# Transformer block: differential attention, gated convolution, merged output projection, post-norm residual

A Trainium2 kernel in Tile, and a series of changes to it. Each change is traced through the code, then its result is given.

The kernel normalises `x`, transposes it into `hT`, and multiplies it by weights split on chip; each operand of `product` is a high and a low F32R part, so it issues three matmuls per contraction step. A loop over four `p` values runs two differential-attention heads, two gated-convolution blocks, and the projections for the next `p`, with results parked in DRAM tiles such as `o_dram` and `cv_dram`. After the attention pool closes, `bpool` takes its space for the gating, layer-norm, merge and output stages. Weights stream through `wpool` in the sequence given by `order`, prefetched by `weight`. Tile derives all semaphores from reads and writes of tiles, gives each tile a slot of its tag at its first write, and orders the instructions when the context is left.

## The inputs

The reference program's inputs, by name, type and shape:

~~~text
x: float32 [1, 1024, 1024]
positions: int32 [1, 1024]
g_pre: float32 [1, 1024]
w_in: float32 [1, 1024, 9216]
conv_w: float32 [1, 31, 1, 1024]
conv_b: float32 [1, 1024]
ln_g: float32 [1, 1024]
ln_b: float32 [1, 1024]
w_conv_proj: float32 [1, 1024, 1024]
lambda_q1: float32 [1, 64]
lambda_k1: float32 [1, 64]
lambda_q2: float32 [1, 64]
lambda_k2: float32 [1, 64]
g_subln: float32 [1, 128]
w_attn_proj: float32 [1, 1024, 1024]
w_out: float32 [1, 1024, 1024]
g_post: float32 [1, 1024]
~~~

## The kernel

This version passes the check below.

~~~python
import math
from contextlib import ExitStack
import numpy as np
import concourse.bass as bass
import concourse.tile as tile
from concourse import bass_utils, mybir
from concourse.masks import make_identity
from concourse._compat import with_exitstack
F32 = mybir.dt.float32
F32R = mybir.dt.float32r
I32 = mybir.dt.int32
AF = mybir.ActivationFunctionType
ALU = mybir.AluOpType
AX = mybir.AxisListType
PSUM = bass.MemoryType.PSUM
DRAM = bass.MemoryType.DRAM
P = 128
D = 1024
T = 1024
NT = T // P
H = 8
HD = 64
ROPE = 16
CHUNK = 64
TAPS = 31
PAD = TAPS - 1
EPS = 1e-6
THETA = 500000.0
LAMBDA_INIT = 0.8 - 0.6 * math.exp(-0.3 * 1)
NEG = -1e30
HALF = 512
OFF_A, OFF_B, OFF_GA, OFF_Q, OFF_K, OFF_V, OFF_GB, OFF_MA, OFF_MB = (
    0, 1024, 2048, 3072, 4096, 5120, 6144, 7168, 8192)
def weight_blocks():
    blocks = []
    for p in range(4):
        maps = [(2 * p + i // 2, i % 2) for i in range(4)]
        q0 = [OFF_Q + h * P + m * HD for h, m in maps]
        k0 = [OFF_K + h * P + m * HD for h, m in maps]
        rope = [b + half * 8 + j for half in range(2) for j in range(8) for b in q0 + k0]
        rest = [b + d for b in q0 + k0 for d in range(ROPE, HD)]
        blocks.append((("qk", p, 0), rope, range(8)))
        for n in range(3):
            blocks.append((("qk", p, n + 1), rest[n * P:(n + 1) * P], range(8)))
        cols = list(range(OFF_V + p * 256, OFF_V + (p + 1) * 256))
        blocks.append((("v", p, 0), cols, range(0, 4)))
        blocks.append((("v", p, 1), cols, range(4, 8)))
    for name, off in (("a", OFF_A), ("b", OFF_B), ("ga", OFF_GA), ("gb", OFF_GB),
                      ("ma", OFF_MA), ("mb", OFF_MB)):
        for i in range(8):
            blocks.append(((name, i), list(range(off + i * P, off + (i + 1) * P)), range(8)))
    return blocks
@with_exitstack
def block_kernel(ctx, tc, x, positions, vecs, conv_w, lambdas, g_subln, g_post,
                 w_in, w_cp, w_ap, w_out, out):
    nc = tc.nc
    sb = lambda name, bufs=1: ctx.enter_context(tc.tile_pool(name=name, bufs=bufs))
    const = sb("const")
    hpool = sb("hpool", 16)
    wpool = sb("wpool", 2)
    half = sb("half", 6)
    tmp_pool = sb("tiny", 4)
    upool = sb("upool", 2)
    cpool = sb("cpool", 1)
    dram = ctx.enter_context(tc.tile_pool(name="dram", bufs=1, space=DRAM))
    ps = ctx.enter_context(tc.tile_pool(name="ps", bufs=2, space=PSUM))
    def low(n):
        return tc.high_priority(offset=-n)
    def psum_g():
        return ps.tile([P, HALF], F32, name="ps_g", tag="g", bufs=2)
    def psum_s():
        return ps.tile([P, 2, HALF], F32, name="ps_s", tag="s", bufs=2)
    def halftile(name="hf", tag="hf", bufs=4):
        return half.tile([P, HALF], F32, name=name, tag=tag, bufs=bufs)
    def sidetile(name):
        return halftile(name, "ha", 4)
    apool_cm = tc.tile_pool(name="attn", bufs=1)
    apool = apool_cm.__enter__()
    blk = [P, D]
    xt = []
    for t in range(NT):
        xx = apool.tile(blk, F32, name="xt", **(dict(tag="Q", bufs=4) if t < 4 else dict(tag="v", bufs=4)))
        nc.sync.dma_start(out=xx, in_=x[t * P:(t + 1) * P, :])
        xt.append(xx)
    ident = const.tile([P, P], F32, name="ident")
    make_identity(nc, ident)
    ones_d = const.tile([P, P], F32, name="ones_d")
    nc.vector.memset(ones_d, 1.0 / D)
    ones_e = const.tile([P, P], F32, name="ones_e")
    nc.vector.memset(ones_e, 1.0 / P)
    vec = const.tile([P, 4, 8], F32, name="vec")
    cw = const.tile([P, 8, TAPS], F32, name="cw")
    gsub = const.tile([P, 1], F32, name="gsub")
    lamv = const.tile([P, 4, HD], F32, name="lamv")
    posi = apool.tile(blk, I32, name="posi", tag="wtH", bufs=2)
    nc.sync.dma_start(out=vec, in_=vecs)
    def load_small():
        nc.sync.dma_start(out=posi, in_=positions.broadcast_to([P, T]))
        nc.sync.dma_start(out=cw, in_=conv_w)
        nc.sync.dma_start(out=gsub, in_=g_subln)
        nc.sync.dma_start(out=lamv, in_=lambdas.broadcast_to([P, 4 * HD]).rearrange("p (a b) -> p a b", a=4))
    epst = const.tile([P, 1], F32, name="epst")
    nc.vector.memset(epst, EPS)
    def rsqrt_small(v, r):
        shp = [v.shape[0], v.shape[1]]
        q = tmp_pool.tile(shp, F32, name="rq", bufs=2)
        nc.vector.reciprocal(out=q, in_=v)
        y = tmp_pool.tile(shp, F32, name="ry", bufs=2)
        nc.scalar.activation(out=y, in_=q, func=AF.Sqrt)
        nc.vector.tensor_tensor(out=q, in0=y, in1=y, op=ALU.mult)
        nc.vector.tensor_tensor(out=q, in0=q, in1=v, op=ALU.mult)
        nc.vector.tensor_scalar(out=q, in0=q, scalar1=-0.5, scalar2=1.5, op0=ALU.mult, op1=ALU.add)
        nc.vector.tensor_tensor(out=r, in0=y, in1=q, op=ALU.mult)
    wsrc = {}
    for i, (key, _, _) in enumerate(weight_blocks()):
        wsrc[key] = w_in[i]
    for i in range(8):
        wsrc[("ap", i)] = w_ap[i]
        wsrc[("cp", i)] = w_cp[i]
    order = []
    order += [("qk", 0, n) for n in range(4)] + [("v", 0, 0), ("v", 0, 1)]
    for p in range(4):
        order += [("b", 2 * p), ("a", 2 * p)]
        if p < 3:
            order += [("qk", p + 1, n) for n in range(4)]
        order += [("b", 2 * p + 1), ("a", 2 * p + 1)]
        if p < 3:
            order += [("v", p + 1, 0), ("v", p + 1, 1)]
    order += [("ma", i) for i in range(8)]
    order += [("gb", i) for i in range(8)]
    for i in range(8):
        order += [("mb", i), ("ap", i)]
    order += [("ga", i) for i in range(8)]
    order += [("cp", i) for i in range(8)]
    loaded = {}
    nextw = [0]
    AHEAD = 3
    def split(src, wH, wL, eng=None):
        raw = wpool.tile(blk, F32, name="wraw", tag="wr", bufs=1)
        nc.sync.dma_start(out=raw, in_=src)
        nc.scalar.copy(out=wH, in_=raw)
        (eng or nc.gpsimd).tensor_tensor(out=wL, in0=raw, in1=wH.bitcast(F32), op=ALU.subtract)
    def load_weight():
        if nextw[0] >= len(order):
            return
        key = order[nextw[0]]
        nextw[0] += 1
        wL = wpool.tile(blk, F32R, name="wL", tag="wL", bufs=3)
        wH = wpool.tile(blk, F32R, name="wH", tag="wH", bufs=3)
        split(wsrc[key], wH, wL)
        loaded[key] = (wH, wL)
    def weight(key):
        while key not in loaded:
            load_weight()
        r = loaded.pop(key)
        while nextw[0] < len(order) and len(loaded) < AHEAD - 1:
            load_weight()
        return r
    def product(acc, lH, lL, rH, rL, n=8):
        for d in range(n):
            a, b, c, e = lH(d), lL(d), rH(d), rL(d)
            nc.tensor.matmul(acc, a, c, start=(d == 0), stop=False)
            nc.tensor.matmul(acc, a, e, start=False, stop=False)
            nc.tensor.matmul(acc, b, c, start=False, stop=(d == n - 1))
    def project(key, rhs, hh, acc=None):
        wH, wL = key
        if acc is None:
            acc = psum_g()
        sl = slice(hh * HALF, (hh + 1) * HALF)
        product(acc, lambda d: wH[:, d * P:(d + 1) * P], lambda d: wL[:, d * P:(d + 1) * P],
                lambda d: rhs[0][d][:, sl], lambda d: rhs[1][d][:, sl])
        return acc
    hH = [hpool.tile(blk, F32R, name="hH", tag="h") for _ in range(8)]
    hL = [hpool.tile(blk, F32R, name="hL", tag="h") for _ in range(8)]
    ss = const.tile([P, 8], F32, name="ss")
    rx = const.tile([P, 8], F32, name="rx")
    load_weight()
    for g in range(2):
        for t in range(4 * g, 4 * g + 4):
            junk = apool.tile(blk, F32, name="junk", tag="wtL", bufs=2)
            nc.scalar.activation(out=junk, in_=xt[t], func=AF.Square, accum_out=ss[:, t:t + 1])
        gs = slice(4 * g, 4 * g + 4)
        nc.vector.tensor_scalar(out=ss[:, gs], in0=ss[:, gs], scalar1=1.0 / D, scalar2=EPS,
                                op0=ALU.mult, op1=ALU.add)
        rsqrt_small(ss[:, gs], rx[:, gs])
        for t in range(4 * g, 4 * g + 4):
            nc.vector.tensor_scalar(out=xt[t], in0=xt[t], scalar1=rx[:, t:t + 1], scalar2=None, op0=ALU.mult)
        sl = slice(g * HALF, (g + 1) * HALF)
        for d in range(8):
            pt = psum_s()[:, 0, :]
            for j in range(4):
                nc.tensor.transpose(out=pt[:, j * P:(j + 1) * P], in_=xt[4 * g + j][:, d * P:(d + 1) * P],
                                    identity=ident)
            nc.scalar.activation(out=hH[d][:, sl], in_=pt, func=AF.Copy, scale=vec[:, 0, d:d + 1])
            nc.vector.scalar_tensor_tensor(out=hL[d][:, sl], in0=pt, scalar=vec[:, 0, d:d + 1],
                                           in1=hH[d].bitcast(F32)[:, sl], op0=ALU.mult, op1=ALU.subtract)
    hT = (hH, hL)
    load_small()
    lam = const.tile([P, 4], F32, name="lam")
    ltmp = half.tile([P, 2, HD], F32, name="ltmp", tag="hf", bufs=4)
    nc.vector.tensor_tensor(out=ltmp, in0=lamv[:, 0::2, :], in1=lamv[:, 1::2, :], op=ALU.mult)
    nc.vector.tensor_reduce(out=lam[:, 0:2], in_=ltmp, op=ALU.add, axis=AX.X)
    nc.scalar.activation(out=lam[:, 0:2], in_=lam[:, 0:2], func=AF.Exp)
    nc.vector.tensor_tensor(out=lam[:, 2:3], in0=lam[:, 1:2], in1=lam[:, 0:1], op=ALU.subtract)
    nc.vector.tensor_scalar(out=lam[:, 2:3], in0=lam[:, 2:3], scalar1=-LAMBDA_INIT, scalar2=None, op0=ALU.add)
    neglam = lam[:, 2:3]
    nc.vector.tensor_scalar(out=gsub, in0=gsub, scalar1=1.0 - LAMBDA_INIT, scalar2=None, op0=ALU.mult)
    nc.vector.tensor_scalar(out=cw, in0=cw, scalar1=0.5, scalar2=None, op0=ALU.mult)
    pat = half.tile([P, 2, 8, 8], F32, name="pat", tag="hf", bufs=4)
    for j in range(8):
        f = float(np.float32(THETA) ** np.float32(-(2.0 * j) / ROPE))
        nc.gpsimd.memset(pat[:, :, j, :], f)
    col = const.tile([P, 4], F32, name="col")
    patf = pat.rearrange("p a b c -> p (a b c)")
    nc.vector.tensor_tensor(out=patf, in0=patf, in1=ident, op=ALU.mult)
    nc.vector.tensor_reduce(out=col[:, 0:1], in_=patf, op=ALU.add, axis=AX.X)
    pat2 = half.tile([P, 16, 8], F32, name="pat2", tag="hf", bufs=4)
    nc.gpsimd.memset(pat2[:, :, 0:4], HD ** -0.5)
    nc.gpsimd.memset(pat2[:, :, 4:8], 1.0)
    patf2 = pat2.rearrange("p a b -> p (a b)")
    nc.vector.tensor_tensor(out=patf2, in0=patf2, in1=ident, op=ALU.mult)
    nc.vector.tensor_reduce(out=col[:, 1:2], in_=patf2, op=ALU.add, axis=AX.X)
    nc.vector.memset(col[0:64, 2:3], HD ** -0.5)
    nc.vector.memset(col[64:128, 2:3], 1.0)
    nc.vector.memset(col[0:64, 3:4], 1.0)
    nc.vector.memset(col[64:128, 3:4], -1.0)
    cos = apool.tile(blk, F32, name="cos", tag="cos")
    sin = apool.tile(blk, F32, name="sin", tag="sin")
    ang = apool.tile(blk, F32, name="ang", tag="K", bufs=2)
    kk = apool.tile(blk, F32, name="kk", tag="K", bufs=2)
    C1 = 6.28125
    C2 = float(np.float32(2 * math.pi - C1))
    C3 = float(np.float32(2 * math.pi - C1 - C2))
    PI = 3.1415925
    MAGIC = 12582912.0
    nc.vector.tensor_copy(out=ang, in_=posi)
    nc.vector.tensor_scalar(out=ang, in0=ang, scalar1=col[:, 0:1], scalar2=None, op0=ALU.mult)
    nc.vector.tensor_scalar(out=kk, in0=ang, scalar1=1.0 / (2 * math.pi), scalar2=MAGIC, op0=ALU.mult, op1=ALU.add)
    nc.vector.tensor_scalar(out=kk, in0=kk, scalar1=-MAGIC, scalar2=None, op0=ALU.add)
    for c in (C1, C2, C3):
        nc.vector.scalar_tensor_tensor(out=ang, in0=kk, scalar=-c, in1=ang, op0=ALU.mult, op1=ALU.add)
    nc.vector.tensor_scalar(out=ang, in0=ang, scalar1=PI, scalar2=-PI, op0=ALU.min, op1=ALU.max)
    nc.scalar.activation(out=kk, in_=ang, func=AF.Abs)
    nc.vector.tensor_scalar(out=kk, in0=kk, scalar1=-1.0, scalar2=math.pi / 2, op0=ALU.mult, op1=ALU.add)
    nc.scalar.activation(out=sin, in_=ang, func=AF.Sin, scale=col[:, 3:4])
    nc.scalar.activation(out=cos, in_=kk, func=AF.Sin)
    nc.vector.tensor_scalar(out=sin, in0=sin, scalar1=col[:, 1:2], scalar2=None, op0=ALU.mult)
    nc.vector.tensor_scalar(out=cos, in0=cos, scalar1=col[:, 1:2], scalar2=None, op0=ALU.mult)
    qk_rope = [dram.tile([P, T], F32, name=f"qk_rope{p}") for p in range(4)]
    qk_rest = [dram.tile([3 * P, T], F32, name=f"qk_rest{p}") for p in range(4)]
    o_dram = [dram.tile([P, T], F32, name=f"o_dram{h}") for h in range(H)]
    yb_dram = [dram.tile([P, T], F32, name=f"yb_dram{i}") for i in range(8)]
    u_dram = [dram.tile([P, T], F32, name=f"u_dram{i}") for i in range(8)]
    ta_dram = [dram.tile([P, T], F32, name=f"ta_dram{i}") for i in range(8)]
    mu_dram = dram.tile([1, T], F32, name="mu_dram")
    cv_dram = [dram.tile([P, T], F32, name=f"cv_dram{i}") for i in range(8)]
    oss_dram = dram.tile([H, T], F32, name="oss_dram")
    ors_dram = dram.tile([H, T], F32, name="ors_dram")
    var_dram = dram.tile([1, T], F32, name="var_dram")
    rs_dram = dram.tile([1, T], F32, name="rs_dram")
    vt = {}
    def qk(p):
        for n in range(4):
            w = weight(("qk", p, n))
            dst = qk_rope[p] if n == 0 else qk_rest[p][(n - 1) * P:n * P]
            for hh in range(2):
                sl = slice(hh * HALF, (hh + 1) * HALF)
                acc = project(w, hT, hh)
                st = halftile("qkst")
                if n == 0:
                    t = halftile("ropet")
                    nc.vector.tensor_tensor(out=t[64:128], in0=acc[0:64], in1=sin[0:64, sl], op=ALU.mult)
                    nc.vector.tensor_tensor(out=t[0:64], in0=acc[64:128], in1=sin[64:128, sl], op=ALU.mult)
                    nc.vector.tensor_tensor(out=st, in0=acc, in1=cos[:, sl], op=ALU.mult)
                    nc.gpsimd.tensor_tensor(out=st, in0=st, in1=t, op=ALU.add)
                else:
                    sc = (HD ** -0.5, col[:, 2:3], 1.0)[n - 1]
                    nc.scalar.activation(out=st, in_=acc, func=AF.Copy, scale=sc)
                nc.sync.dma_start(out=dst[:, sl], in_=st)
    def values(p):
        w0 = weight(("v", p, 0))
        w1 = weight(("v", p, 1))
        vH = [apool.tile([P, 4, 256], F32R, name="vH", tag="v", bufs=4) for _ in range(2)]
        vL = [apool.tile([P, 4, 256], F32R, name="vL", tag="v", bufs=4) for _ in range(2)]
        ws = (w0, w1)
        for t2 in range(4):
            acc = psum_g().rearrange("p (a b) -> p a b", a=2)
            for u in range(2):
                sl = slice((2 * t2 + u) * P, (2 * t2 + u + 1) * P)
                product(acc[:, u, :],
                        lambda d: hH[d][:, sl], lambda d: hL[d][:, sl],
                        lambda d: ws[d // 4][0][:, (d % 4) * 256:(d % 4 + 1) * 256],
                        lambda d: ws[d // 4][1][:, (d % 4) * 256:(d % 4 + 1) * 256])
            g, o = t2 // 2, (t2 % 2) * 2
            nc.scalar.copy(out=vH[g][:, o:o + 2, :], in_=acc)
            nc.vector.tensor_tensor(out=vL[g][:, o:o + 2, :], in0=acc, in1=vH[g].bitcast(F32)[:, o:o + 2, :],
                                    op=ALU.subtract)
        vt[p] = (vH, vL)
    def stacks(p, i):
        k = apool.tile(blk, F32R, name="kst", tag="K", bufs=2)
        qh = apool.tile(blk, F32R, name="qh", tag="Q", bufs=4)
        ql = apool.tile(blk, F32R, name="ql", tag="Q", bufs=4)
        for c in range(2):
            sl = slice(c * HALF, (c + 1) * HALF)
            raws = []
            for m, base in ((4 + i, 192), (i, 0)):
                raw = sidetile("qkraw")
                for r0 in (0, 64):
                    nc.sync.dma_start(out=raw[r0:r0 + ROPE], in_=qk_rope[p][m::8, sl])
                    nc.sync.dma_start(out=raw[r0 + ROPE:r0 + 64],
                                      in_=qk_rest[p][base + 48 * i:base + 48 * (i + 1), sl])
                raws.append(raw)
            nc.scalar.copy(out=k[:, sl], in_=raws[0])
            nc.gpsimd.tensor_tensor(out=k[64:128, sl], in0=raws[0][64:128], in1=k.bitcast(F32)[64:128, sl],
                                    op=ALU.subtract)
            nc.scalar.copy(out=qh[:, sl], in_=raws[1])
            nc.gpsimd.tensor_tensor(out=ql[:, sl], in0=raws[1], in1=qh.bitcast(F32)[:, sl], op=ALU.subtract)
        return k, qh, ql
    def head(p, hh):
        h = 2 * p + hh
        st = [stacks(p, 2 * hh + m) for m in range(2)]
        vH, vL = vt[p]
        vs = slice(hh * P, (hh + 1) * P)
        o = apool.tile(blk, F32, name="o", tag="o", bufs=1)
        for j in range(4):
            nb = 2 * j + 2
            wtH = [apool.tile([P, 4, 256], F32R, name="wtH", tag="wtH", bufs=2) for _ in range((nb + 3) // 4)]
            wtL = [apool.tile([P, 4, 256], F32R, name="wtL", tag="wtL", bufs=2) for _ in range((nb + 3) // 4)]
            for u in range(2):
                i = 2 * j + u
                n = (i + 1) * P
                qs = slice(i * P, (i + 1) * P)
                nm = tmp_pool.tile([P, 2], F32, name="nm")
                Z = tmp_pool.tile([P, 2], F32, name="Z")
                es = []
                if n <= HALF:
                    s = psum_s()
                    views = [s[:, m:m + 1, :n] for m in range(2)]
                else:
                    views = [psum_s()[:, :, :n // 2] for m in range(2)]
                for m in range(2):
                    k, qh, ql = st[m]
                    sv = views[m]
                    c, w = sv.shape[1], sv.shape[2]
                    for a in range(c):
                        ks = slice(a * w, (a + 1) * w)
                        nc.tensor.matmul(sv[:, a, :], qh[:, qs], k[:, ks], start=True, stop=False)
                        nc.tensor.matmul(sv[:, a, :], ql[:, qs], k[:, ks], start=False, stop=True)
                    nc.vector.memset(sv[0:64, c - 1, w - 64:w], NEG)
                    nc.vector.tensor_reduce(out=nm[:, m:m + 1], in_=sv, op=ALU.max,
                                            axis=AX.XY, negate=True)
                    e = apool.tile(blk, F32, name="e", tag="e", bufs=3)
                    nc.scalar.activation(out=e[:, :n].rearrange("p (a b) -> p a b", a=c), in_=sv, func=AF.Exp,
                                         bias=nm[:, m:m + 1], accum_out=Z[:, m:m + 1])
                    es.append(e)
                rz = tmp_pool.tile([P, 2], F32, name="rz")
                nc.vector.reciprocal(out=rz, in_=Z)
                nc.vector.tensor_tensor(out=rz[:, 1:2], in0=rz[:, 1:2], in1=neglam, op=ALU.mult)
                nc.scalar.activation(out=es[1][:, :n], in_=es[1][:, :n], func=AF.Copy, scale=rz[:, 1:2])
                nc.vector.scalar_tensor_tensor(out=es[0][:, :n], in0=es[0][:, :n], scalar=rz[:, 0:1],
                                               in1=es[1][:, :n], op0=ALU.mult, op1=ALU.add)
                for g in range((i + 4) // 4):
                    nk = min(4, i + 1 - 4 * g)
                    pt = ps.tile([P, 4, P], F32, name="ps_t", tag="t", bufs=1)
                    for b in range(nk):
                        kb = 4 * g + b
                        nc.tensor.transpose(out=pt[:, b, :], in_=es[0][:, kb * P:(kb + 1) * P], identity=ident)
                    us = slice(u * P, (u + 1) * P)
                    nc.scalar.copy(out=wtH[g][:, :nk, us], in_=pt[:, :nk, :])
                    nc.vector.tensor_tensor(out=wtL[g][:, :nk, us], in0=pt[:, :nk, :],
                                            in1=wtH[g].bitcast(F32)[:, :nk, us], op=ALU.subtract)
            g, b = (nb - 1) // 4, (nb - 1) % 4
            nc.gpsimd.memset(wtH[g].bitcast(F32)[:, b, 0:P], 0.0)
            nc.gpsimd.memset(wtL[g].bitcast(F32)[:, b, 0:P], 0.0)
            av = ps.tile([P, 256], F32, name="ps_av", tag="av", bufs=1)
            product(av, lambda d: vH[d // 4][:, d % 4, vs], lambda d: vL[d // 4][:, d % 4, vs],
                    lambda d: wtH[d // 4][:, d % 4, :], lambda d: wtL[d // 4][:, d % 4, :], n=nb)
            nc.scalar.copy(out=o[:, j * 256:(j + 1) * 256], in_=av)
        nc.sync.dma_start(out=o_dram[h], in_=o)
        for c in range(2):
            row = sidetile("row")
            sl = slice(c * HALF, (c + 1) * HALF)
            sq = sidetile("osq")
            nc.gpsimd.tensor_tensor(out=sq, in0=o[:, sl], in1=o[:, sl], op=ALU.mult)
            pr = ps.tile([P, HALF], F32, name="ps_r", tag="t", bufs=1)
            nc.tensor.matmul(pr, ones_e, sq, start=True, stop=True)
            nc.scalar.copy(out=row[0:1, :], in_=pr[0:1, :])
            nc.sync.dma_start(out=oss_dram[h:h + 1, sl], in_=row[0:1, :])
    LOW = 20000
    def glu(i):
        w = weight(("b", i))
        ths = []
        for hh in range(2):
            acc = project(w, hT, hh)
            th = halftile("th")
            nc.scalar.activation(out=th, in_=acc, func=AF.Tanh, scale=0.5)
            ths.append(th)
        w = weight(("a", i))
        for hh in range(2):
            acc = project(w, hT, hh)
            nc.vector.scalar_tensor_tensor(out=ths[hh], in0=ths[hh], scalar=1.0, in1=acc, op0=ALU.add, op1=ALU.mult)
            nc.sync.dma_start(out=u_dram[i][:, hh * HALF:(hh + 1) * HALF], in_=ths[hh])
        with low(LOW):
            conv(i)
    def conv(i):
        u = upool.tile([P, PAD + T], F32, name="u", tag="u")
        nc.gpsimd.memset(u[:, 0:PAD], 0.0)
        nc.sync.dma_start(out=u[:, PAD:], in_=u_dram[i])
        a = cpool.tile(blk, F32, name="cv", tag="c")
        nc.vector.tensor_scalar(out=a, in0=u[:, 0:T], scalar1=cw[:, i, 0:1], scalar2=vec[:, 1, i:i + 1],
                                op0=ALU.mult, op1=ALU.add)
        for k in range(1, TAPS):
            nc.vector.scalar_tensor_tensor(out=a, in0=u[:, k:k + T], scalar=cw[:, i, k:k + 1], in1=a,
                                           op0=ALU.mult, op1=ALU.add)
        nc.sync.dma_start(out=cv_dram[i], in_=a)
    qk(0)
    values(0)
    for p in range(4):
        head(p, 0)
        head(p, 1)
        glu(2 * p)
        if p < 3:
            qk(p + 1)
        glu(2 * p + 1)
        if p < 3:
            values(p + 1)
    for i in range(8):
        w = weight(("ma", i))
        for hh in range(2):
            acc = project(w, hT, hh)
            th = halftile("th")
            nc.scalar.activation(out=th, in_=acc, func=AF.Tanh, scale=0.5)
            nc.sync.dma_start(out=ta_dram[i][:, hh * HALF:(hh + 1) * HALF], in_=th)
    orow = tmp_pool.tile([P, HD], F32, name="orow", bufs=1)
    orr = tmp_pool.tile([P, HD], F32, name="orr", bufs=1)
    nc.sync.dma_start(out=orow, in_=oss_dram.rearrange("h (a b) -> (h a) b", b=HD))
    nc.vector.tensor_scalar(out=orow, in0=orow, scalar1=EPS, scalar2=None, op0=ALU.add)
    rsqrt_small(orow, orr)
    nc.sync.dma_start(out=ors_dram.rearrange("h (a b) -> (h a) b", b=HD), in_=orr)
    apool_cm.__exit__(None, None, None)
    bpool = sb("bpool", 20)
    def block(name, dt=F32):
        return bpool.tile(blk, dt, name=name, tag="b")
    ogH, ogL = [], []
    for h in range(8):
        o = block("o")
        nc.sync.dma_start(out=o, in_=o_dram[h])
        r = block("or")
        nc.sync.dma_start(out=r, in_=ors_dram[h:h + 1, :].broadcast_to([P, T]))
        nc.vector.scalar_tensor_tensor(out=o, in0=o, scalar=gsub, in1=r, op0=ALU.mult, op1=ALU.mult)
        w = weight(("gb", h))
        a, b = block("ogH", F32R), block("ogL", F32R)
        for hh in range(2):
            sl = slice(hh * HALF, (hh + 1) * HALF)
            acc = project(w, hT, hh)
            sg = halftile("sg")
            nc.scalar.activation(out=sg, in_=acc, func=AF.Silu)
            nc.vector.tensor_tensor(out=o[:, sl], in0=o[:, sl], in1=sg, op=ALU.mult)
        nc.scalar.copy(out=a, in_=o)
        nc.gpsimd.tensor_tensor(out=b, in0=o, in1=a.bitcast(F32), op=ALU.subtract)
        ogH.append(a)
        ogL.append(b)
    if True:
        tot = block("tot")
        nc.sync.dma_start(out=tot, in_=cv_dram[0])
        for i in range(1, 8):
            c = (cpool, upool)[i % 2].tile(blk, F32, name="cvs", tag="cu"[i % 2])
            nc.sync.dma_start(out=c, in_=cv_dram[i])
            nc.vector.tensor_tensor(out=tot, in0=tot, in1=c, op=ALU.add)
        for hh in range(2):
            sl = slice(hh * HALF, (hh + 1) * HALF)
            pm = psum_s()[:, 0, :]
            nc.tensor.matmul(pm, ones_d, tot[:, sl], start=True, stop=True)
            row = sidetile("row")
            nc.scalar.copy(out=row[0:1, :], in_=pm[0:1, :])
            nc.sync.dma_start(out=mu_dram[:, sl], in_=row[0:1, :])
        mu = upool.tile(blk, F32, name="mu", tag="u")
        nc.sync.dma_start(out=mu, in_=mu_dram.broadcast_to([P, T]))
        for i in range(8):
            c = cpool.tile(blk, F32, name="cvr", tag="c")
            nc.sync.dma_start(out=c, in_=cv_dram[i])
            nc.vector.tensor_tensor(out=c, in0=c, in1=mu, op=ALU.subtract)
            if i == 0:
                nc.scalar.activation(out=tot, in_=c, func=AF.Square)
            else:
                sq = upool.tile(blk, F32, name="sq", tag="u")
                nc.scalar.activation(out=sq, in_=c, func=AF.Square)
                nc.vector.tensor_tensor(out=tot, in0=tot, in1=sq, op=ALU.add)
        for hh in range(2):
            row = sidetile("row")
            sl = slice(hh * HALF, (hh + 1) * HALF)
            pm = psum_s()[:, 0, :]
            nc.tensor.matmul(pm, ones_d, tot[:, sl], start=True, stop=True)
            nc.scalar.copy(out=row[0:1, :], in_=pm[0:1, :])
            nc.sync.dma_start(out=var_dram[:, sl], in_=row[0:1, :])
        vcol = tmp_pool.tile([P, 8], F32, name="vcol", bufs=1)
        vr = tmp_pool.tile([P, 8], F32, name="vr", bufs=1)
        nc.sync.dma_start(out=vcol, in_=var_dram.rearrange("o (a b) -> (o a) b", b=8))
        nc.vector.tensor_scalar(out=vcol, in0=vcol, scalar1=EPS, scalar2=None, op0=ALU.add)
        rsqrt_small(vcol, vr)
        nc.sync.dma_start(out=rs_dram.rearrange("o (a b) -> (o a) b", b=8), in_=vr)
    for i in range(8):
        w = weight(("mb", i))
        ths = []
        for hh in range(2):
            acc = project(w, hT, hh)
            th = halftile("th")
            nc.scalar.activation(out=th, in_=acc, func=AF.Tanh, scale=0.5)
            ths.append(th)
        w = weight(("ap", i))
        yb = block("yb")
        for hh in range(2):
            acc = project(w, (ogH, ogL), hh)
            nc.vector.scalar_tensor_tensor(out=yb[:, hh * HALF:(hh + 1) * HALF], in0=ths[hh], scalar=1.0,
                                           in1=acc, op0=ALU.add, op1=ALU.mult)
        nc.sync.dma_start(out=yb_dram[i], in_=yb)
    mu = upool.tile(blk, F32, name="mu2", tag="u")
    nc.sync.dma_start(out=mu, in_=mu_dram.broadcast_to([P, T]))
    rs = upool.tile(blk, F32, name="rs", tag="u")
    nc.sync.dma_start(out=rs, in_=rs_dram.broadcast_to([P, T]))
    zH, zL = [], []
    for i in range(8):
        c = cpool.tile(blk, F32, name="cvr", tag="c")
        nc.sync.dma_start(out=c, in_=cv_dram[i])
        nc.vector.tensor_tensor(out=c, in0=c, in1=mu, op=ALU.subtract)
        nc.vector.tensor_tensor(out=c, in0=c, in1=rs, op=ALU.mult)
        nc.scalar.activation(out=c, in_=c, func=AF.Silu, scale=vec[:, 2, i:i + 1], bias=vec[:, 3, i:i + 1])
        w = weight(("ga", i))
        a = block("zH", F32R)
        b = block("zL", F32R)
        for hh in range(2):
            sl = slice(hh * HALF, (hh + 1) * HALF)
            acc = project(w, hT, hh)
            sg = halftile("sg")
            nc.scalar.activation(out=sg, in_=acc, func=AF.Silu)
            nc.vector.tensor_tensor(out=c[:, sl], in0=c[:, sl], in1=sg, op=ALU.mult)
        nc.scalar.copy(out=a, in_=c)
        nc.gpsimd.tensor_tensor(out=b, in0=c, in1=a.bitcast(F32), op=ALU.subtract)
        zH.append(a)
        zL.append(b)
    yH, yL = [], []
    for i in range(8):
        w = weight(("cp", i))
        yb = block("ybr")
        nc.sync.dma_start(out=yb, in_=yb_dram[i])
        a = hpool.tile(blk, F32R, name="yH", tag="h")
        b = hpool.tile(blk, F32R, name="yL", tag="h")
        t = block("tar")
        nc.sync.dma_start(out=t, in_=ta_dram[i])
        for hh in range(2):
            sl = slice(hh * HALF, (hh + 1) * HALF)
            acc = project(w, (zH, zL), hh)
            nc.vector.scalar_tensor_tensor(out=t[:, sl], in0=t[:, sl], scalar=1.0, in1=acc, op0=ALU.add, op1=ALU.mult)
            nc.gpsimd.tensor_tensor(out=t[:, sl], in0=t[:, sl], in1=yb[:, sl], op=ALU.add)
            nc.scalar.copy(out=a[:, sl], in_=t[:, sl])
            nc.gpsimd.tensor_tensor(out=b[:, sl], in0=t[:, sl], in1=a.bitcast(F32)[:, sl], op=ALU.subtract)
        yH.append(a)
        yL.append(b)
    woH, woL = [], []
    for d in range(8):
        a, b = block("woH", F32R), block("woL", F32R)
        split(w_out[d], a, b, (nc.vector, nc.gpsimd)[d % 2])
        woH.append(a)
        woL.append(b)
    gp = cpool.tile(blk, F32, name="gp", tag="c")
    nc.sync.dma_start(out=gp, in_=g_post.broadcast_to([P, D]))
    for t in range(NT):
        ts = slice(t * P, (t + 1) * P)
        xr = upool.tile(blk, F32, name="xr", tag="u")
        nc.sync.dma_start(out=xr, in_=x[ts, :])
        acc = psum_s()
        s2 = tmp_pool.tile([P, 2], F32, name="s2")
        for n in range(2):
            nsl = slice(n * HALF, (n + 1) * HALF)
            product(acc[:, n, :], lambda d: yH[d][:, ts], lambda d: yL[d][:, ts],
                    lambda d: woH[d][:, nsl], lambda d: woL[d][:, nsl])
            junk = halftile("junk")
            nc.scalar.activation(out=junk, in_=acc[:, n, :], func=AF.Square, accum_out=s2[:, n:n + 1])
        v = tmp_pool.tile([P, 1], F32, name="v1")
        nc.vector.tensor_tensor(out=v, in0=s2[:, 0:1], in1=s2[:, 1:2], op=ALU.add)
        nc.vector.tensor_scalar(out=v, in0=v, scalar1=0.25 / D, scalar2=EPS, op0=ALU.mult, op1=ALU.add)
        r = tmp_pool.tile([P, 1], F32, name="r1")
        rsqrt_small(v, r)
        nc.vector.tensor_scalar(out=r, in0=r, scalar1=0.5, scalar2=None, op0=ALU.mult)
        for n in range(2):
            nsl = slice(n * HALF, (n + 1) * HALF)
            res = halftile("res")
            nc.vector.scalar_tensor_tensor(out=res, in0=acc[:, n, :], scalar=r, in1=gp[:, nsl],
                                           op0=ALU.mult, op1=ALU.mult)
            nc.vector.tensor_tensor(out=res, in0=res, in1=xr[:, nsl], op=ALU.add)
            nc.sync.dma_start(out=out[ts, nsl], in_=res)
def kernel(**inputs):
    import concourse.bacc as _bacc
    from concourse.bass_utils import run_bass_kernel_spmd as _run
    a = {k: np.asarray(v) for k, v in inputs.items()}
    cont = np.ascontiguousarray
    w = a["w_in"][0].reshape(8, P, -1)
    w_in = np.stack([w[list(tiles)][:, :, cols].transpose(1, 0, 2).reshape(P, -1)
                     for _, cols, tiles in weight_blocks()])
    square = lambda m: cont(m.reshape(8, P, 8, P).transpose(2, 1, 0, 3).reshape(8, P, D))
    arrays = {
        "x": cont(a["x"][0]),
        "positions": cont(a["positions"]),
        "vecs": cont(np.stack([a[n][0].reshape(8, P).T for n in ("g_pre", "conv_b", "ln_g", "ln_b")], axis=1)),
        "conv_w": cont(a["conv_w"][0, :, 0].reshape(TAPS, 8, P).transpose(2, 1, 0)),
        "lambdas": cont(np.concatenate([a[n] for n in ("lambda_q1", "lambda_k1", "lambda_q2", "lambda_k2")], axis=1)),
        "g_subln": cont(a["g_subln"].reshape(P, 1)),
        "g_post": cont(a["g_post"]),
        "w_in": cont(w_in),
        "w_cp": square(a["w_conv_proj"][0]),
        "w_ap": square(a["w_attn_proj"][0]),
        "w_out": cont(a["w_out"][0].reshape(8, P, D)),
    }
    nc = _bacc.Bacc("TRN2", target_bir_lowering=False, num_devices=1)
    args = [nc.dram_tensor(n, v.shape, mybir.dt.from_np(v.dtype), kind="ExternalInput").ap()
            for n, v in arrays.items()]
    args.append(nc.dram_tensor("out", (T, D), F32, kind="ExternalOutput").ap())
    with tile.TileContext(nc) as tc:
        block_kernel(tc, *args)
    r = _run(nc, [arrays], core_ids=[0])
    return r.results[0]["out"].reshape(1, T, D)
~~~

## The check

Each version is built for the chip and then run in the instruction-level simulator with its race detector on. The run must end, and the outputs must be finite and agree with the reference within bounds. A version can fail by a data race (a PSUM bank conflict among them), a semaphore race, a deadlock, NaN or inf, wrong values, a read of memory that it has not written, or a refusal by the build. The simulator fills memory that was never written with NaN and refuses most reads of bytes that still belong to an earlier tile. Tile gives a tile its slot at its first write; tiles of one tag take their slots in the order in which the code first writes them, while other ready work may be reordered; a deadlock over slots is found when the kernel is built.

## Change 1, to the kernel above

~~~diff
--- before.py
+++ after.py
@@ -378,9 +378,9 @@
             nc.scalar.copy(out=o[:, j * 256:(j + 1) * 256], in_=av)
         nc.sync.dma_start(out=o_dram[h], in_=o)
         for c in range(2):
-            row = sidetile("row")
+            row = halftile("row")
             sl = slice(c * HALF, (c + 1) * HALF)
-            sq = sidetile("osq")
+            sq = halftile("osq")
             nc.gpsimd.tensor_tensor(out=sq, in0=o[:, sl], in1=o[:, sl], op=ALU.mult)
             pr = ps.tile([P, HALF], F32, name="ps_r", tag="t", bufs=1)
             nc.tensor.matmul(pr, ones_e, sq, start=True, stop=True)
@@ -424,13 +424,6 @@
         glu(2 * p + 1)
         if p < 3:
             values(p + 1)
-    for i in range(8):
-        w = weight(("ma", i))
-        for hh in range(2):
-            acc = project(w, hT, hh)
-            th = halftile("th")
-            nc.scalar.activation(out=th, in_=acc, func=AF.Tanh, scale=0.5)
-            nc.sync.dma_start(out=ta_dram[i][:, hh * HALF:(hh + 1) * HALF], in_=th)
     orow = tmp_pool.tile([P, HD], F32, name="orow", bufs=1)
     orr = tmp_pool.tile([P, HD], F32, name="orr", bufs=1)
     nc.sync.dma_start(out=orow, in_=oss_dram.rearrange("h (a b) -> (h a) b", b=HD))
@@ -438,9 +431,48 @@
     rsqrt_small(orow, orr)
     nc.sync.dma_start(out=ors_dram.rearrange("h (a b) -> (h a) b", b=HD), in_=orr)
     apool_cm.__exit__(None, None, None)
-    bpool = sb("bpool", 20)
+    bpool = sb("bpool", 23)
     def block(name, dt=F32):
         return bpool.tile(blk, dt, name=name, tag="b")
+    with low(LOW):
+        tot = block("tot")
+        nc.sync.dma_start(out=tot, in_=cv_dram[0])
+        for i in range(1, 8):
+            c = (cpool, upool)[i % 2].tile(blk, F32, name="cvs", tag="cu"[i % 2])
+            nc.sync.dma_start(out=c, in_=cv_dram[i])
+            nc.gpsimd.tensor_tensor(out=tot, in0=tot, in1=c, op=ALU.add)
+        for hh in range(2):
+            sl = slice(hh * HALF, (hh + 1) * HALF)
+            pm = psum_s()[:, 0, :]
+            nc.tensor.matmul(pm, ones_d, tot[:, sl], start=True, stop=True)
+            row = halftile("row")
+            nc.scalar.copy(out=row[0:1, :], in_=pm[0:1, :])
+            nc.sync.dma_start(out=mu_dram[:, sl], in_=row[0:1, :])
+        mu = upool.tile(blk, F32, name="mu", tag="u")
+        nc.sync.dma_start(out=mu, in_=mu_dram.broadcast_to([P, T]))
+        for i in range(8):
+            c = cpool.tile(blk, F32, name="cvr", tag="c")
+            nc.sync.dma_start(out=c, in_=cv_dram[i])
+            nc.vector.tensor_tensor(out=c, in0=c, in1=mu, op=ALU.subtract)
+            if i == 0:
+                nc.scalar.activation(out=tot, in_=c, func=AF.Square)
+            else:
+                sq = upool.tile(blk, F32, name="sq", tag="u")
+                nc.scalar.activation(out=sq, in_=c, func=AF.Square)
+                nc.vector.tensor_tensor(out=tot, in0=tot, in1=sq, op=ALU.add)
+        for hh in range(2):
+            row = halftile("row")
+            sl = slice(hh * HALF, (hh + 1) * HALF)
+            pm = psum_s()[:, 0, :]
+            nc.tensor.matmul(pm, ones_d, tot[:, sl], start=True, stop=True)
+            nc.scalar.copy(out=row[0:1, :], in_=pm[0:1, :])
+            nc.sync.dma_start(out=var_dram[:, sl], in_=row[0:1, :])
+        vcol = tmp_pool.tile([P, 8], F32, name="vcol", bufs=1)
+        vr = tmp_pool.tile([P, 8], F32, name="vr", bufs=1)
+        nc.sync.dma_start(out=vcol, in_=var_dram.rearrange("o (a b) -> (o a) b", b=8))
+        nc.vector.tensor_scalar(out=vcol, in0=vcol, scalar1=EPS, scalar2=None, op0=ALU.add)
+        rsqrt_small(vcol, vr)
+        nc.sync.dma_start(out=rs_dram.rearrange("o (a b) -> (o a) b", b=8), in_=vr)
     ogH, ogL = [], []
     for h in range(8):
         o = block("o")
~~~

The change adds a low-priority copy of the convolution statistics ahead of the `gb` loop, removes the `ma` loop, uses `halftile` for `row` and `osq` in `head`, and gives `bpool` 23 slots. Two things are to be checked: whether each `ta_dram[i]` is written before the `cp` loop loads it into `tar`, and whether 23 slots of `bpool` fit in SBUF beside the pools still open.

`ta_dram[i]` was filled by the `th` stores of the `ma` loop, which the diff deletes. The `cp` loop keeps `nc.sync.dma_start(out=t, in_=ta_dram[i])`, so eight DRAM tiles are read with no write. `order` also keeps its eight `("ma", i)` entries, so by the end of `weight(("gb", 0))` eight pairs that nothing pops have been queued for three slots per tag. The unwritten reads are a fault for the simulator to find, and the unused pairs are at least waste, which concerns slots and the order of instructions, settled on leaving the context. Pool space is a sum of sizes and is checked earlier, while `block_kernel` is still running.

`bpool` has one tag of `[P, D]` fp32 tiles, 4 KiB per partition each, so 23 slots need 92 KiB. `apool_cm.__exit__` has freed the attention pool. Still open are `hpool` 16 × 4 = 64 KiB, `wpool` (1 + 3 + 3) × 4 = 28, `half` 8 × 2 = 16, `upool` about 8.25 and `cpool` 4, together 120.25 KiB. The Trainium skill's SBUF page gives about 208 KiB usable per partition. That leaves 87.75 KiB before `const` and `tiny` are counted, less than 92, so `bpool` cannot be placed.

Verdict: the build refuses it.

Result: the version was refused by the build.

~~~text
ValueError: Not enough space for pool "bpool" with 92 kb per partition, max_allocated=0 in MemoryType.SB. There was 81.5 kb per partition left
  Pool allocated at kernel.py:57
  line 651, in kernel: block_kernel(tc, *args)
~~~

## Change 2, to the kernel above

~~~diff
--- before.py
+++ after.py
@@ -126,17 +126,17 @@
         order += [("b", 2 * p + 1), ("a", 2 * p + 1)]
         if p < 3:
             order += [("v", p + 1, 0), ("v", p + 1, 1)]
-    order += [("ma", i) for i in range(8)]
     order += [("gb", i) for i in range(8)]
     for i in range(8):
         order += [("mb", i), ("ap", i)]
+    order += [("ma", i) for i in range(8)]
     order += [("ga", i) for i in range(8)]
     order += [("cp", i) for i in range(8)]
     loaded = {}
     nextw = [0]
-    AHEAD = 3
+    AHEAD = 2
     def split(src, wH, wL, eng=None):
-        raw = wpool.tile(blk, F32, name="wraw", tag="wr", bufs=1)
+        raw = wpool.tile(blk, F32, name="wraw", tag="wr")
         nc.sync.dma_start(out=raw, in_=src)
         nc.scalar.copy(out=wH, in_=raw)
         (eng or nc.gpsimd).tensor_tensor(out=wL, in0=raw, in1=wH.bitcast(F32), op=ALU.subtract)
@@ -145,8 +145,8 @@
             return
         key = order[nextw[0]]
         nextw[0] += 1
-        wL = wpool.tile(blk, F32R, name="wL", tag="wL", bufs=3)
-        wH = wpool.tile(blk, F32R, name="wH", tag="wH", bufs=3)
+        wL = wpool.tile(blk, F32R, name="wL", tag="wL")
+        wH = wpool.tile(blk, F32R, name="wH", tag="wH")
         split(wsrc[key], wH, wL)
         loaded[key] = (wH, wL)
     def weight(key):
@@ -349,7 +349,7 @@
                     nc.vector.memset(sv[0:64, c - 1, w - 64:w], NEG)
                     nc.vector.tensor_reduce(out=nm[:, m:m + 1], in_=sv, op=ALU.max,
                                             axis=AX.XY, negate=True)
-                    e = apool.tile(blk, F32, name="e", tag="e", bufs=3)
+                    e = apool.tile(blk, F32, name="e", tag="e", bufs=4)
                     nc.scalar.activation(out=e[:, :n].rearrange("p (a b) -> p a b", a=c), in_=sv, func=AF.Exp,
                                          bias=nm[:, m:m + 1], accum_out=Z[:, m:m + 1])
                     es.append(e)
@@ -424,13 +424,6 @@
         glu(2 * p + 1)
         if p < 3:
             values(p + 1)
-    for i in range(8):
-        w = weight(("ma", i))
-        for hh in range(2):
-            acc = project(w, hT, hh)
-            th = halftile("th")
-            nc.scalar.activation(out=th, in_=acc, func=AF.Tanh, scale=0.5)
-            nc.sync.dma_start(out=ta_dram[i][:, hh * HALF:(hh + 1) * HALF], in_=th)
     orow = tmp_pool.tile([P, HD], F32, name="orow", bufs=1)
     orr = tmp_pool.tile([P, HD], F32, name="orr", bufs=1)
     nc.sync.dma_start(out=orow, in_=oss_dram.rearrange("h (a b) -> (h a) b", b=HD))
@@ -438,7 +431,7 @@
     rsqrt_small(orow, orr)
     nc.sync.dma_start(out=ors_dram.rearrange("h (a b) -> (h a) b", b=HD), in_=orr)
     apool_cm.__exit__(None, None, None)
-    bpool = sb("bpool", 20)
+    bpool = sb("bpool", 21)
     def block(name, dt=F32):
         return bpool.tile(blk, dt, name=name, tag="b")
     ogH, ogL = [], []
@@ -514,6 +507,13 @@
             nc.vector.scalar_tensor_tensor(out=yb[:, hh * HALF:(hh + 1) * HALF], in0=ths[hh], scalar=1.0,
                                            in1=acc, op0=ALU.add, op1=ALU.mult)
         nc.sync.dma_start(out=yb_dram[i], in_=yb)
+    for i in range(8):
+        w = weight(("ma", i))
+        for hh in range(2):
+            acc = project(w, hT, hh)
+            th = halftile("th")
+            nc.scalar.activation(out=th, in_=acc, func=AF.Tanh, scale=0.5)
+            nc.sync.dma_start(out=ta_dram[i][:, hh * HALF:(hh + 1) * HALF], in_=th)
     mu = upool.tile(blk, F32, name="mu2", tag="u")
     nc.sync.dma_start(out=mu, in_=mu_dram.broadcast_to([P, T]))
     rs = upool.tile(blk, F32, name="rs", tag="u")
~~~

The change moves the `ma` loop and its `order` entries after the `mb`/`ap` loop, sets `AHEAD` to 2 with two slots each for `wr`, `wL` and `wH`, and enlarges `e` and `bpool`. Two things are to be checked: whether `order` still matches the sequence of `weight` calls, and whether `values` can hold two weight pairs while `weight` prefetches a third into two slots.

`order` now ends with eight `gb`, eight `mb`/`ap` pairs, eight `ma`, eight `ga` and eight `cp`. The loops call `weight` in that sequence: `("gb", h)`, then `("mb", i)` and `("ap", i)`, then `("ma", i)`, `("ga", i)`, `("cp", i)`. The part before `gb` follows `qk`, `values` and `glu` call by call. Every loaded key is the next one popped.

`len(loaded) < AHEAD - 1` now keeps one pair prefetched. In `values`, `w0` and `w1` fill both slots of `wH` and `wL`, and the second `weight` call queues a third pair. Its `raw` may sit in a `wr` slot while its write to `wH` waits. The eight products of 24 matmuls read only `hH`, `hL`, `w0` and `w1`. Their results go to `vH` and `vL`, whose slots come from `xt[4]` to `xt[7]` or from the previous heads, which read no later weight. So the products finish, `w0` is released, and the wait ends.

Space also suffices. `attn` and `bpool` each need 21 × 4 = 84 KiB, at different times; 208 − 116.25 for the large pools, less under 6.5 for `const` and `tiny`, leaves over 85.

Verdict: it passes the check.

Result: the version passed the check.

## Change 3, to the kernel above

~~~diff
--- before.py
+++ after.py
@@ -174,17 +174,19 @@
     hL = [hpool.tile(blk, F32R, name="hL", tag="h") for _ in range(8)]
     ss = const.tile([P, 8], F32, name="ss")
     rx = const.tile([P, 8], F32, name="rx")
-    load_weight()
     for g in range(2):
         for t in range(4 * g, 4 * g + 4):
             junk = apool.tile(blk, F32, name="junk", tag="wtL", bufs=2)
-            nc.scalar.activation(out=junk, in_=xt[t], func=AF.Square, accum_out=ss[:, t:t + 1])
-        gs = slice(4 * g, 4 * g + 4)
-        nc.vector.tensor_scalar(out=ss[:, gs], in0=ss[:, gs], scalar1=1.0 / D, scalar2=EPS,
-                                op0=ALU.mult, op1=ALU.add)
-        rsqrt_small(ss[:, gs], rx[:, gs])
-        for t in range(4 * g, 4 * g + 4):
-            nc.vector.tensor_scalar(out=xt[t], in0=xt[t], scalar1=rx[:, t:t + 1], scalar2=None, op0=ALU.mult)
+            c = slice(t, t + 1)
+            nc.scalar.activation(out=junk, in_=xt[t], func=AF.Square, accum_out=ss[:, c])
+            nc.vector.tensor_scalar(out=ss[:, c], in0=ss[:, c], scalar1=1.0 / D, scalar2=EPS,
+                                    op0=ALU.mult, op1=ALU.add)
+            rsqrt_small(ss[:, c], rx[:, c])
+            nc.vector.tensor_scalar(out=xt[t], in0=xt[t], scalar1=rx[:, c], scalar2=None, op0=ALU.mult)
+        if g == 0:
+            nc.sync.dma_start(out=vec, in_=vecs)
+            load_weight()
+            load_small()
         sl = slice(g * HALF, (g + 1) * HALF)
         for d in range(8):
             pt = psum_s()[:, 0, :]
@@ -195,7 +197,6 @@
             nc.vector.scalar_tensor_tensor(out=hL[d][:, sl], in0=pt, scalar=vec[:, 0, d:d + 1],
                                            in1=hH[d].bitcast(F32)[:, sl], op0=ALU.mult, op1=ALU.subtract)
     hT = (hH, hL)
-    load_small()
     lam = const.tile([P, 4], F32, name="lam")
     ltmp = half.tile([P, 2, HD], F32, name="ltmp", tag="hf", bufs=4)
     nc.vector.tensor_tensor(out=ltmp, in0=lamv[:, 0::2, :], in1=lamv[:, 1::2, :], op=ALU.mult)
~~~

The change normalises each `xt[t]` separately instead of in groups of four, and issues a second load of `vec`, the first `load_weight` and `load_small` inside the first group. Two things are to be checked: whether each column of `rx` is computed from its finished `ss` column before scaling `xt[t]`, and whether `vec` holds `vecs` at every read despite being written twice.

For each `t`, `nc.scalar.activation` writes `ss[:, c]` through `accum_out`, then `nc.vector.tensor_scalar` scales the same column in place. `rsqrt_small(ss[:, c], rx[:, c])` takes a `[P, 1]` view, makes `q` and `y`, and ends by writing `rx[:, c]`. Only then does the code scale `xt[t]` by `rx[:, c]`. Each step reads a tile the step before wrote, so Tile orders every link, between Vector and Scalar and also between two Vector instructions. `rq` and `ry` have two slots each, so a third call waits for the first call's last read, which needs nothing later. All four rows of a group are scaled before its transposes read them.

`vec` is loaded once near the top and again under `if g == 0:`, both times from `vecs`. Its first reads, `scale=vec[:, 0, d:d + 1]` and `scalar=vec[:, 0, d:d + 1]`, stand in the `d` loop after both loads. The second load is a tracked write after a write, and the reads depend on it, so they see the finished data. `load_small` is likewise recorded before the first reads of `posi`, `cw`, `gsub` and `lamv`.

Verdict: it passes the check.

Result: the version passed the check.

## Change 4, on top of change 2

~~~diff
--- before.py
+++ after.py
@@ -251,7 +251,6 @@
     o_dram = [dram.tile([P, T], F32, name=f"o_dram{h}") for h in range(H)]
     yb_dram = [dram.tile([P, T], F32, name=f"yb_dram{i}") for i in range(8)]
     u_dram = [dram.tile([P, T], F32, name=f"u_dram{i}") for i in range(8)]
-    ta_dram = [dram.tile([P, T], F32, name=f"ta_dram{i}") for i in range(8)]
     mu_dram = dram.tile([1, T], F32, name="mu_dram")
     cv_dram = [dram.tile([P, T], F32, name=f"cv_dram{i}") for i in range(8)]
     oss_dram = dram.tile([H, T], F32, name="oss_dram")
@@ -431,7 +430,7 @@
     rsqrt_small(orow, orr)
     nc.sync.dma_start(out=ors_dram.rearrange("h (a b) -> (h a) b", b=HD), in_=orr)
     apool_cm.__exit__(None, None, None)
-    bpool = sb("bpool", 21)
+    bpool = sb("bpool", 23)
     def block(name, dt=F32):
         return bpool.tile(blk, dt, name=name, tag="b")
     ogH, ogL = [], []
@@ -507,13 +506,14 @@
             nc.vector.scalar_tensor_tensor(out=yb[:, hh * HALF:(hh + 1) * HALF], in0=ths[hh], scalar=1.0,
                                            in1=acc, op0=ALU.add, op1=ALU.mult)
         nc.sync.dma_start(out=yb_dram[i], in_=yb)
+    ta = []
     for i in range(8):
         w = weight(("ma", i))
+        t = block("ta")
         for hh in range(2):
             acc = project(w, hT, hh)
-            th = halftile("th")
-            nc.scalar.activation(out=th, in_=acc, func=AF.Tanh, scale=0.5)
-            nc.sync.dma_start(out=ta_dram[i][:, hh * HALF:(hh + 1) * HALF], in_=th)
+            nc.scalar.activation(out=t[:, hh * HALF:(hh + 1) * HALF], in_=acc, func=AF.Tanh, scale=0.5)
+        ta.append(t)
     mu = upool.tile(blk, F32, name="mu2", tag="u")
     nc.sync.dma_start(out=mu, in_=mu_dram.broadcast_to([P, T]))
     rs = upool.tile(blk, F32, name="rs", tag="u")
@@ -527,7 +527,7 @@
         nc.scalar.activation(out=c, in_=c, func=AF.Silu, scale=vec[:, 2, i:i + 1], bias=vec[:, 3, i:i + 1])
         w = weight(("ga", i))
         a = block("zH", F32R)
-        b = block("zL", F32R)
+        b = block("zL", F32R) if i < 7 else upool.tile(blk, F32R, name="zL", tag="u")
         for hh in range(2):
             sl = slice(hh * HALF, (hh + 1) * HALF)
             acc = project(w, hT, hh)
@@ -545,8 +545,7 @@
         nc.sync.dma_start(out=yb, in_=yb_dram[i])
         a = hpool.tile(blk, F32R, name="yH", tag="h")
         b = hpool.tile(blk, F32R, name="yL", tag="h")
-        t = block("tar")
-        nc.sync.dma_start(out=t, in_=ta_dram[i])
+        t = ta[i]
         for hh in range(2):
             sl = slice(hh * HALF, (hh + 1) * HALF)
             acc = project(w, (zH, zL), hh)
~~~

The change keeps the `ma` results in SBUF as `ta` instead of `ta_dram`, gives `bpool` 23 slots, and places the last `zL` in `upool`. Two things are to be checked: whether `ybr` can obtain a `bpool` slot while `ta`, `zH` and `zL` hold theirs, and whether 23 slots of `bpool` fit in SBUF beside the other open pools.

`ta` holds 8 tiles of `bpool`, `zH` 8 and `zL` 7, the eighth `zL` being in `upool`. That is all 23 slots, and `ybr` asks for another. The products read `zH` and `zL`, and their PSUM results are drained by `nc.vector.scalar_tensor_tensor` into `t[:, sl]`, which reads `ta[i]` and `acc` but not `yb`. So all sixteen products can run while `ybr` waits, other ready work being free to move ahead. After the last product `zH` and `zL` are released, and `ybr` gets a slot. No circle closes there.

`block` tiles are 1024 fp32 values, 4 KiB per partition, so 23 slots need 92 KiB. When `bpool` is opened the attention pool has been closed. Still open are `hpool` 16 × 4 = 64 KiB, `wpool` 6 × 4 = 24, `half` 8 × 2 = 16, `upool` about 8.25 and `cpool` 4, together 116.25. The Trainium skill's SBUF page gives about 208 KiB usable, which leaves 91.75 KiB. `const` and `tiny` take about 6 KiB more, so under 86 remain. `bpool` cannot be placed, and the build refuses the kernel.

Verdict: the build refuses it.

Result: the version was refused by the build.

~~~text
ValueError: Not enough space for pool "bpool" with 92 kb per partition, max_allocated=0 in MemoryType.SB. There was 85.5 kb per partition left
  Pool allocated at kernel.py:57
  line 618, in kernel: block_kernel(tc, *args)
~~~
